# A change to a kernel

A Trainium2 kernel in raw Bass. Each change is traced through the code before it is run; then its result is given, and at the end why.

## The inputs

From the reference program:

~~~python
D_MODEL = 1024
BATCH = 1
SEQ = 512
DEPTH = 2
CHUNK = 64
D_MIX = D_MODEL
GDN_HEADS = 4
GDN_HEAD_DIM = 128
GDN_WIDTH = GDN_HEADS * GDN_HEAD_DIM
GDN_CONV = 4
CONV_WIDTH = D_MIX - GDN_WIDTH
CONV_KERNEL = 31
D_FF = 2816
NORM_EPS = 1e-6
Q0 = 0
K0 = Q0 + GDN_WIDTH
V0 = K0 + GDN_WIDTH
Z0 = V0 + GDN_WIDTH
A0 = Z0 + GDN_WIDTH
B0 = A0 + GDN_HEADS
G0 = B0 + GDN_HEADS
IN_COLS = G0 + 2 * CONV_WIDTH
kernel_name = "hybrid_gdn_conformer_conv_macaron"
_drawn_inputs = setup_inputs
def setup_inputs(seed: int = 0) -> dict:
    key = jax.random.key(seed)
    ks = jax.random.split(key, 24)
    L, D = DEPTH, D_MODEL
    nrm = lambda k, s, fan: jax.random.normal(k, s, jnp.float32) * (fan ** -0.5)
    gain = lambda k, s: 1.0 + 0.05 * jax.random.normal(k, s, jnp.float32)
    dt = jnp.exp(jax.random.uniform(ks[9], (L, GDN_HEADS), jnp.float32, math.log(1e-3), math.log(1e-1)))
    return {
        "x": jax.random.normal(ks[0], (BATCH, SEQ, D), jnp.float32),
        "ffn1_norm_pre": gain(ks[1], (L, D)),
        "ffn1_w_in": nrm(ks[2], (L, D, 2 * D_FF), D),
        "ffn1_w_out": nrm(ks[3], (L, D_FF, D), D_FF),
        "ffn1_norm_post": gain(ks[4], (L, D)),
        "mix_norm_pre": gain(ks[5], (L, D)),
        "mix_w_in": nrm(ks[6], (L, D, IN_COLS), D),
        "gdn_conv_w": nrm(ks[7], (L, GDN_CONV, 3 * GDN_WIDTH), GDN_CONV),
        "gdn_a_log": jnp.log(jax.random.uniform(ks[8], (L, GDN_HEADS), jnp.float32, 1.0, 16.0)),
        "gdn_dt_bias": dt + jnp.log(-jnp.expm1(-dt)),
        "gdn_out_norm": gain(ks[10], (L, GDN_HEAD_DIM)),
        "cm_dw_w": nrm(ks[11], (L, CONV_KERNEL, CONV_WIDTH), CONV_KERNEL),
        "cm_dw_b": 0.02 * jax.random.normal(ks[12], (L, CONV_WIDTH), jnp.float32),
        "cm_ln_g": gain(ks[13], (L, CONV_WIDTH)),
        "cm_ln_b": 0.02 * jax.random.normal(ks[14], (L, CONV_WIDTH), jnp.float32),
        "mix_w_out": nrm(ks[15], (L, D_MIX, D), D_MIX),
        "mix_norm_post": gain(ks[16], (L, D)),
        "ffn2_norm_pre": gain(ks[17], (L, D)),
        "ffn2_w_in": nrm(ks[18], (L, D, 2 * D_FF), D),
        "ffn2_w_out": nrm(ks[19], (L, D_FF, D), D_FF),
        "ffn2_norm_post": gain(ks[20], (L, D)),
        "block_norm": gain(ks[21], (L, D)),
    }
def setup_inputs(seed=0):
    import zlib
    import numpy as np
    out = dict(_drawn_inputs(seed))
    spreads = {}
    factors = {'cm_ln_b': 3.093}
    for name, (base, spread) in spreads.items():
        noise = np.random.default_rng([zlib.crc32(name.encode()), seed]).standard_normal(out[name].shape)
        drawn = base * np.exp(spread * noise) if base else spread * noise
        out[name] = __import__('jax').numpy.asarray(drawn.astype(out[name].dtype))
    for name, factor in factors.items():
        out[name] = (out[name] * factor).astype(out[name].dtype)
    return out
~~~

## The kernel

This version passes the check below. Parts that the changes do not touch are left out, as marked.

~~~python
from contextlib import ExitStack
import concourse.bass as bass
from concourse import mybir
F32 = mybir.dt.float32
F32R = mybir.dt.float32r
BF16 = mybir.dt.bfloat16
ALU = mybir.AluOpType
ACT = mybir.ActivationFunctionType
AX_X = mybir.AxisListType.X
P = 128
SLOTS = 4
EPS = 1e-6
class Steps:
    def __init__(self, eng, sem):
        self.eng, self.sem, self.n = eng, sem, 0
# ... lines 16 to 23 left out
def trunk_kernel(nc, x, ffn1_norm_pre, ffn1_w_in, ffn1_w_out, ffn1_norm_post, mix_norm_pre, mix_w_in,
# ... lines 25 to 27 left out
    L, D = ffn1_norm_pre.shape
    T = x.shape[1]
    FF = ffn1_w_out.shape[1]
# ... lines 31 to 34 left out
    CW = cm_dw_w.shape[2]
    KD = D // P
    KF = FF // P
    NC = T // P
# ... lines 39 to 42 left out
    IN_U = 2 * KF
    OUT_PARTS = [(0, 8), (8, 7), (15, 7)]
    FFN_U = IN_U + len(OUT_PARTS) * KD
    MIX_IN_U = 2 * CT + 4 * H
    MIX_U = MIX_IN_U + KD
    UNITS = 2 * FFN_U + MIX_U
    UBASE = [0, FFN_U + MIX_U]
# ... lines 50 to 56 left out
    NXS, NSQ, NST, NY, NP = 3 * KD, 7 * KD, 7, 3 * KD, 2 * KF
    GAINS = [ffn1_norm_pre, ffn1_norm_post, mix_norm_pre, mix_norm_post, ffn2_norm_pre, ffn2_norm_post,
             block_norm]
    G_F1PRE, G_F1POST, G_MPRE, G_MPOST, G_F2PRE, G_F2POST, G_BLOCK = range(0, 7 * KD, KD)
    C_QKV = 7 * KD
    C_DWB = C_QKV + GTAPS * 3 * H
    C_LNG, C_LNB, C_OUT = C_DWB + CT, C_DWB + 2 * CT, C_DWB + 3 * CT
    ROWS_A = C_OUT + 1
    ROWS_B = CTAPS * CT
    C_DW = ROWS_A
    NCONST = ROWS_A + ROWS_B
    assert ROWS_A <= P and ROWS_B <= P
    base = -(-nc.sbuf_base // 32) * 32
    XT_B = T * 4
    def at(name, shape, dt, offset):
        return nc.alloc_sbuf_tensor_at(name, shape, dt, offset=base + offset)
    o_x = 0
    o_xh = o_x + KD * XT_B
    o_xl = o_xh + KD * XT_B
# ... lines 76 to 79 left out
    o_tmp = o_h + 2 * KF * XT_B
    o_sq = o_tmp + 5 * XT_B
    o_rs = o_sq + 2 * XT_B
    o_c = o_rs + XT_B
    xt = at("xt", [P, KD, T], F32, o_x)
    xh = at("xh", [P, KD, T], F32R, o_xh)
    xl = at("xl", [P, KD, T], F32R, o_xl)
    yg = at("yg", [P, KD, T], F32, o_xh)
    raw = at("raw", [P, SLOTS, 8, P], F32, o_raw)
    wh = at("wh", [P, SLOTS, 8, P], F32R, o_wh)
    wl = at("wl", [P, SLOTS, 8, P], F32R, o_wl)
    hh = at("hh", [P, KF, T], F32R, o_h)
    hl = at("hl", [P, KF, T], F32R, o_h + KF * XT_B)
    gs = at("gs", [P, 2, T], F32, o_tmp)
    us = at("us", [P, 2, T], F32, o_tmp + 2 * XT_B)
    hf = at("hf", [P, T], F32, o_tmp + 4 * XT_B)
    acc = at("acc", [P, T], F32, o_tmp + 4 * XT_B)
    upd = at("upd", [P, 2, T], F32, o_tmp)
    sqr = at("sqr", [P, 2, T], F32, o_sq)
    rs = at("rs", [P, T], F32, o_rs)
# ... lines 100 to 105 stand in the diff
    kdec = at("kdec", [P, H, NC, P], F32, o_h + 8192)
    hig = at("hig", [P, H, T], F32R, o_h + 8192)
    qT = at("qT", [P, H, T], F32, o_h + 16384)
# ... lines 109 to 152 left out
    def const(name, shape, dt=F32, size=4):
        n = size
        for s in shape[1:]:
            n *= s
        t = at(name, shape, dt, co[0])
        co[0] += -(-n // 32) * 32
        return t
    ident = const("ident", [P, P])
# ... lines 161 to 166 left out
    identb = const("identb", [P, P], BF16, 2)
    never = const("never", [P, P], BF16, 2)
    call = const("call", [P, L, NCONST])
    hcall = const("hcall", [P, L, 2, H])
    wabr = const("wabr", [P, L, KD, 2 * H])
    wab = const("wab", [P, KD, 4 * H], F32R)
    gpre = const("gpre", [P, L, KD])
    rcol = const("rcol", [P, NC])
    rsq = const("rsq", [P, NC])
    rblk = const("rblk", [P, NC])
    sblk = const("sblk", [P, NC])
# ... lines 178 to 183 stand in the diff
    ctx = ExitStack()
    with ctx:
# ... lines 186 to 193 stand in the diff
            return ctx.enter_context(nc.semaphore(name))
        raw_full = [sem(f"raw_full{i}") for i in range(SLOTS)]
        added = [sem(f"added{i}") for i in range(SLOTS)]
        minus_hi = sem("minus_hi")
        hi_full, lo_full, unit_done = sem("hi_full"), sem("lo_full"), sem("unit_done")
# ... lines 199 to 211 stand in the diff
        y_done = sem("y_done")
        dve_step, pair_step = sem("dve_step"), sem("pair_step")
        mix_free = sem("mix_free")
# ... lines 215 to 236 left out
        kg_ready, wy_full, wy_ready = sem("kg_ready"), sem("wy_full"), sem("wy_ready")
        vn_full, vn_ready, o_full, o_free, su_full, s_ready = [
            sem(n) for n in ("vn_full", "vn_ready", "o_full", "o_free", "su_full", "s_ready")]
# ... lines 240 to 246 stand in the diff
            return 6 * l + max(l - 1, 0) + q + (1 if l >= 1 and q >= 1 else 0)
        def xsq_before(l, stage):
            return (3 * l + max(l - 1, 0) + stage + (1 if l >= 1 and stage >= 1 else 0)) * KD
        def xsum_before(l, stage):
            return xsq_before(l, stage) // KD * (KD - 1)
        def in_bank(b):
            return res[:, b, :] if b < 4 else pq[:, b - 4, :]
        first_bank = [[0, 2, 0] if l % 2 == 0 else [2, 0, 0] for l in range(L)]
        assert L <= 2
        def unit_bank(r, stage, l):
            return r if r in (4, 5) else (first_bank[l][stage] + (r if r < 4 else r - 6)) % 4
# ... lines 258 to 260 left out
        def turn_bank(k, g, l):
            return in_bank(head_bank(2 * g, l)) if k == 0 else res[:, 2 * g, :]
        def z_bank(n):
            return bc[:, :] if n == 0 else res[:, n % 2, :]
        def key_bank(h):
            return bc[:, :] if h % 2 else res[:, 1 + h, :]
        def y_bank(m, stage, l):
# ... lines 268 to 273 stand in the diff
            rows = [(0, G_ * KD, g[l].rearrange("(r p) -> r p", p=P)) for G_, g in enumerate(GAINS)]
            rows += [(0, C_QKV, gdn_conv_w[l].rearrange("k (r p) -> (k r) p", p=P)),
                     (0, C_DWB, cm_dw_b[l].rearrange("(r p) -> r p", p=P)),
# ... lines 277 to 282 left out
            eng.dma_start(hcall[:, l, 0, :], gdn_a_log[l:l + 1, :].broadcast_to([P, H])).then_inc(heads_sem, 16)
            eng.dma_start(hcall[:, l, 1, :], gdn_dt_bias[l:l + 1, :].broadcast_to([P, H])).then_inc(heads_sem, 16)
# ... lines 285 to 287 left out
        def _(sp):
            for c in range(NC):
                sp.dma_start(xin[:, c, :], x[0, c * P:(c + 1) * P, :]).then_inc(s_load, 16)
            def load(n, slot, src, l):
                sp.wait_ge(lo_full, l * UNITS + n + 1)
                sp.dma_start(raw[:, slot, 0:src.shape[1], :], src).then_inc(raw_full[slot], 16)
            for l in range(L):
                def ffn(f):
                    w_in = ffn_w[f][0].rearrange("l (k p) c -> l p k c", p=P)
                    w_out = ffn_w[f][1].rearrange("l (k p) c -> l p k c", p=P)
                    def two_pairs(i):
                        for q in range(2):
                            for half in range(2):
                                col = i * (2 * P) + (q * P + half * FF)
                                load(i * 4 + (UBASE[f] + 2 * q + half), 2 * q + half,
                                     w_in[l, :, :, bass.ds(col, P)], l)
                    first = f == 0 and l == 0
                    if first:
                        two_pairs(0)
                        for later in range(1, L):
# ... lines 308 to 313 stand in the diff
                                n = q * 3 + part
                                load(i * 12 + (UBASE[f] + IN_U + n), n % SLOTS,
                                     w_out[l, :, k0:k0 + nk, bass.ds(i * (4 * P) + q * P, P)], l)
# ... lines 317 to 319 left out
                for r in range(MIX_U):
# ... lines 321 to 329 left out
                    if r - SLOTS in ADDED:
                        sp.wait_ge(added[r % SLOTS], 16 * added_count(r - SLOTS, l))
                        sp.dma_start(raw[:, r % SLOTS, :, :], src).then_inc(raw_full[r % SLOTS], 16)
                    else:
# ... lines 334 to 343 stand in the diff
            pool.memset(ones[:], 1.0).then_inc(s_seed, 1)
            pool.memset(eps[:], EPS).then_inc(s_seed, 1)
            pool.memset(pmask[:], 1.0).then_inc(s_seed, 1)
            pool.wait_ge(s_seed, 4)
            pool.affine_select(out=ident[:], in_=ident[:], compare_op=ALU.not_equal, fill=1.0, base=0,
# ... lines 349 to 353 left out
            for n, s in enumerate(LEVELS[1:]):
# ... lines 355 to 368 left out
            pool.affine_select(out=fold[:], in_=fold[:], compare_op=ALU.not_equal, fill=1.0, base=0,
                               pattern=[[-1, 2 * H]], channel_multiplier=1).then_inc(s_mask, 1)
# ... lines 371 to 376 stand in the diff
                    pool.dma_start(wl[:, r % SLOTS, :, :].bitcast(F32), raw[:, r % SLOTS, :, :],
                                   accum_op=ALU.add).then_inc(added[r % SLOTS], 16)
        @block.tensor
        def _(pe):
            pe.sem_inc(unit_done, SLOTS)
            pe.wait_ge(s_mask, 3)
            pe.wait_ge(s_load, 16 * NC)
            def turn_constants(l, bank):
                pe.wait_ge(s_rows if l == 0 else s_rows2, 16 * 13 * max(l, 1))
                for which, n in ((0, ROWS_A), (1, ROWS_B)):
                    pe.transpose(bank[:, which * P:which * P + n], crows[0:n, l, which, :],
                                 ident[0:n, 0:n]).then_inc(s_cturn, 1)
            for k in range(KD):
                if k == 4:
                    turn_constants(0, pq[:, 0, :])
                if k >= 4:
                    pe.wait_ge(x_turned_b if k % 2 else x_turned, (k - 4) // 2 + 1)
# ... lines 394 to 400 left out
            def token_sums(src, at0=0, first=True, last=True):
                for c in range(NC):
                    mm = pe.matmul(stat[:, at0 + c:at0 + c + 1], src[:, c * P:(c + 1) * P], ones[:, 0:1],
                                   start=first and c == 0, stop=last, skip_group_check=True)
                return mm
            def x_sums(stage, l):
                pe.wait_ge(xsum, xsum_before(l, stage + 1))
                if stage == 0 and l > 0:
                    token_sums(acc[:], 0)
                    token_sums(accb[:], NC, first=False).then_inc(ssq_full, 1)
# ... lines 411 to 437 left out
            def first_units(u0, stage, stat_q, l):
                banks = [in_bank(unit_bank(n, stage, l)) for n in range(4)]
# ... lines 440 to 447 left out
                for k in range(KD if stage or l else 0):
# ... lines 449 to 455 left out
                    for n in range(3):
                        mm = pe.matmul(banks[n], wh[:, n, k, :], xl[:, k, :], start=False, stop=k == KD - 1)
                        if k == KD - 1:
                            mm.then_inc(unit_done, 1)
                pe.wait_ge(y_done, YB + (3 * l + stage) * KD)
                pe.wait_ge(lo_full, l * UNITS + (u0 + 3 + 1 + SLOTS))
# ... lines 462 to 464 left out
                mm.then_inc(unit_done, 1)
                for n in (4, 5):
                    pe.wait_ge(lo_full, l * UNITS + (u0 + n + 1 + SLOTS))
# ... lines 468 to 473 left out
                    mm.then_inc(unit_done, 1)
# ... lines 475 to 480 left out
            def weights(r, l):
                if r in ADDED:
                    pe.wait_ge(added[r % SLOTS], 16 * added_count(r, l))
                else:
                    pe.wait_ge(lo_full, l * UNITS + (MBASE + r + 1 + SLOTS))
            def in_unit(n, slot, bank, l, r=None):
                if r is None:
                    pe.wait_ge(lo_full, l * UNITS + n + (1 + SLOTS))
                else:
                    weights(r, l)
# ... lines 491 to 496 stand in the diff
                def pair(p, odd, free):
                    pe.wait_ge(pair_free, l * NP + f * KF + free)
                    for half in range(2):
                        in_unit(p * 2 + (u0 + half), 2 * odd + half, unit_bank(8 - 2 * odd + half, stage, l), l)
                pair(3, 1, 1)
                pair(4, 0, 2)
                with pe.Fori(0, (KF - 6) // 2) as i:
# ... lines 504 to 509 stand in the diff
                            pe.wait_ge(h_ready, l * NP + (f * KF + KF - 1))
                        pe.wait_ge(y_done, l * NY + i * 4 + (YB + stage * KD + q - 3))
                        for part, (k0, nk) in enumerate(OUT_PARTS):
                            n = 3 * q + part
                            pe.wait_ge(lo_full, l * UNITS + i * 12 + (u0 + IN_U + n + 1 + SLOTS))
                            for j in range(nk):
                                k = k0 + j
                                if q == 0 and k == KF - 1:
                                    pe.wait_ge(h_ready, l * NP + (f * KF + KF))
                                mm = tile(in_bank(y_bank(q, stage, l)), n % SLOTS, j, hh[:, k, :], hl[:, k, :], k == 0,
                                          k == KF - 1)
                            mm.then_inc(unit_done, 1)
                y_sums(stage, l)
                spread([1, 5][f], l)
            for l in range(L):
# ... lines 525 to 805 left out
                for m in range(KD):
                    if m >= 4:
                        pe.wait_ge(y_done, l * NY + (YB + KD + m - 3))
                        weights(MIX_IN_U + m, l)
                        mix_out(m, 0)
                    mix_out(m, 1).then_inc(unit_done, 1)
# ... lines 812 to 841 stand in the diff
                act.wait_ge(raw_full[slot], l * (16 * PER_SLOT) + _slot_count(n, slot))
                act.wait_ge(unit_done, l * UNITS + n + 1)
                act.activation(wh[:, slot, 0:nk, :], raw[:, slot, 0:nk, :], ACT.Copy).then_inc(hi_full, 1)
            def mixer_high(r, l):
                high(MBASE + r, r % SLOTS, 8, l)
                if r in ADDED:
                    act.activation(wl[:, r % SLOTS, :, :], raw[:, r % SLOTS, :, :], ACT.Copy,
                                   scale=-1.0).then_inc(minus_hi, 1)
            def _slot_count(n, slot):
                return (n - slot) * (16 // SLOTS) + 16
            def root(q, l, part=0):
                act.wait_ge(ssq_full, 6 * l + q + 1)
                act.activation(rsq[:], stat[:, 0:NC], ACT.Sqrt, bias=eps[:, 0:1], scale=1.0 / D).then_inc(root_ready, 1)
            def inputs(stage, gain, u0, l):
                for k in range(KD):
                    if stage == 0 and l == 0:
# ... lines 858 to 861 left out
                        act.wait_ge(x_turned_b if k % 2 else x_turned, k // 2 + 1)
                    else:
                        act.wait_ge(x_ready, l * NXR + ((stage - 1) * KD + k + 1))
                    act.activation(xh[:, k, :], xt[:, k, :], ACT.Copy, scale=gain[:, k:k + 1]).then_inc(xh_ready, 1)
# ... lines 866 to 869 left out
                for k in range(KD):
# ... lines 871 to 874 left out
                    act.activation(sqr[:, k % 2, :] if k else acc[:], xt[:, k, :], ACT.Square).then_inc(xsq_ready, 1)
                    if two:
                        g = call[:, l - 1, G_BLOCK + k:G_BLOCK + k + 1]
                        act.activation(sqb[:, k % 2, :] if k else accb[:], xt[:, k, :], ACT.Square,
                                       scale=g).then_inc(xsq_ready, 1)
# ... lines 880 to 882 left out
            def y_square(bank, m, stage, l):
                if m > 2:
                    act.wait_ge(ysum, l * NYQ + (stage * (KD - 2) + m - 2))
                act.activation(sqr[:, m % 2, :] if m else acc[:], res[:, bank, :], ACT.Square).then_inc(ysq_ready, 1)
            def y_scaled(bank, m, gain, l):
                act.activation(yg[:, m, :], res[:, bank, :], ACT.Copy,
                               scale=call[:, l, gain + m:gain + m + 1]).then_inc(y_done, 1)
# ... lines 890 to 893 left out
            def ffn(f, l):
                stage, u0 = 2 * f, UBASE[f]
                if f == 0:
                    if l == 1:
                        act.wait_ge(s_one, L - 1)
# ... lines 899 to 904 left out
                if f == 0 and l > 0:
                    act.wait_ge(block_ready, l)
                    act.activation(rsq[:], sblk[:], ACT.Sqrt, bias=eps[:, 0:1], scale=1.0 / D).then_inc(root_ready, 1)
                row_out([0, 4][f], 2 * f, l)
                def pair(p, odd, sizes=(8, 8), ahead=0):
                    for half in range(ahead, 2):
                        high(p * 2 + (u0 + 4 + half), 2 * odd + half, sizes[half], l)
                    act.wait_ge(gate_scaled, l * NP + f * KF + p + 1)
                    act.activation(gs[:, odd, :], gs[:, odd, :], ACT.Silu).then_inc(silu_done, 1)
                pair(0, 0, ahead=2)
                pair(1, 1, ahead=1)
                pair(2, 0)
                with act.Fori(0, (KF - 6) // 2) as i:
                    pair(i * 2 + 3, 1)
# ... lines 919 to 927 stand in the diff
                for m in range(KD):
                    for part in range(3):
# ... lines 930 to 936 stand in the diff
                        y_square(y_bank(m, stage, l), m, stage, l)
# ... lines 938 to 945 stand in the diff
            def odd_tile(k):
                act.wait_ge(s_xturn, k + 1)
                act.activation(xt[:, k, :], res[:, k % 4, :], ACT.Copy).then_inc(x_turned_b, 1)
            odd_tile(1)
            odd_tile(3)
            high(0, 0, 8, 0)
            odd_tile(5)
            odd_tile(7)
            for l in range(L):
# ... lines 955 to 960 left out
                def activate(n):
                    act.wait_ge(cv_ready, l * 3 * H + n + 1)
                    dst = (kT, vT, qT)[n // H][:, n % H, :]
                    act.activation(dst, cacc[:, n % 2, :], ACT.Silu).then_inc(act_kvqz, 1)
                    if n // H != 1:
                        act.wait_ge(act_kvqz, l * 4 * H + n + 1)
                        act.activation((ksqQ if n // H else ksqK)[:, n % H, :], dst, ACT.Square).then_inc(l2_sq, 1)
                def softplus():
# ... lines 969 to 974 left out
                    act.activation(gt["lnv"][:, 0:16], gt["na"][:, 0:16], ACT.Ln, bias=1.0).then_inc(ln_ready, 1)
# ... lines 976 to 993 left out
                for r in range(Z_U):
# ... lines 995 to 1018 left out
                    if n == 7:
                        act.wait_ge(sums_out, l + 1)
                        act.activation(gt["ss"][:, 0:16], sums[:, 32:48], ACT.Sqrt,
                                       bias=eps[:, 0:1]).then_inc(l2_root, 1)
# ... lines 1023 to 1037 left out
                def turned_tile(i):
# ... lines 1039 to 1044 left out
                    bank, dst, factor = (key_bank(h), kdec, "kd") if i >= H else (bc, vb, "ss")
                    for c in range(NC):
                        n = h * NC + c
                        ins = act.activation(dst[:, h, c, :], bank[:, c * P:(c + 1) * P], ACT.Copy,
                                             scale=gt[factor][:, n:n + 1])
# ... lines 1050 to 1111 left out
                def o_square(c):
                    act.wait_ge(o_free, l * NC + c + 1)
                    for h in range(H):
                        n = h * NC + c
                        ins = act.activation(osq[:, c % 2, h, :], on[:, h, c, :], ACT.Square,
                                             accum_out=gt["oss"][:, n:n + 1])
# ... lines 1118 to 1127 left out
                def keys_out(c):
                    act.wait_ge(wy_full, l * (NC - 1) + c)
                    act.activation(Wy[:, :, c, :], bc[:, :].rearrange("p (h t) -> p h t", h=H), ACT.Copy,
                                   scale=-1.0).then_inc(wy_ready, 1)
# ... lines 1132 to 1166 left out
                def u_square(t):
                    act.wait_ge(uc_ready, l * CT + t + 1)
                    act.activation(glu[:, t, PADC:], u[:, t, :], ACT.Square).then_inc(usq_ready, 1)
# ... lines 1170 to 1181 left out
                act.activation(rsq[:], stat[:, 0:NC], ACT.Sqrt, bias=eps[:, 0:1],
                               scale=1.0 / CW).then_inc(uroot, 1)
                for t in range(CT):
                    act.wait_ge(un_ready, l * CT + t + 1)
                    act.activation(u[:, t, :], u[:, t, :], ACT.Silu, bias=call[:, l, C_LNB + t:C_LNB + t + 1],
                                   scale=call[:, l, C_LNG + t:C_LNG + t + 1]).then_inc(us_ready, 1)
                    act.wait_ge(us_ready, l * CT + t + 1)
                    act.activation(hic[:, t, :], u[:, t, :], ACT.Copy).then_inc(uh_ready, 1)
                for m in range(KD):
                    if m < KD - 1:
                        high(MBASE + MIX_IN_U + m + SLOTS, m % SLOTS, 8, l)
                    else:
                        act.wait_ge(unit_done, l * UNITS + (MBASE + MIX_U + SLOTS))
                    if m < KD - 1:
                        y_square(m % 4, m, 1, l)
                        y_scaled(m % 4, m, G_MPOST, l)
                    else:
# ... lines 1199 to 1221 stand in the diff
            dve.sem_inc(lo_full, SLOTS)
            dve.wait_ge(s_seed, 4)
            def even_tile(k):
                dve.wait_ge(s_xturn, k + 1)
                dve.tensor_copy(xt[:, k, :], res[:, k % 4, :]).then_inc(x_turned, 1)
            def constants(l, which, bank):
                n, at0 = ((ROWS_A, 0), (ROWS_B, ROWS_A))[which]
                dve.wait_ge(s_cturn, 2 * l + 2)
                dve.tensor_copy(call[:, l, at0:at0 + n], bank[:, which * P:which * P + n]).then_inc(s_cc, 1)
            def half_gains(l):
                dve.wait_ge(s_cc, 4 * l + 2)
                for g in (G_F1POST, G_F2POST):
                    dve.tensor_scalar(call[:, l, g:g + KD], call[:, l, g:g + KD], 0.5, None,
                                      ALU.mult).then_inc(s_cc, 1)
            def later_constants():
# ... lines 1237 to 1241 left out
                for l in range(1, L):
                    dve.tensor_tensor(gpre[:, l, :], call[:, l, G_F1PRE:G_F1PRE + KD],
                                      call[:, l - 1, G_BLOCK:G_BLOCK + KD], ALU.mult).then_inc(s_one, 1)
# ... lines 1245 to 1249 left out
            def row(q, l, col):
                dve.wait_ge(root_ready, rows_before(l, q) + 1)
                dve.reciprocal(col[:], rsq[:]).then_inc(col_ready, 1)
            def block_rows(l):
                dve.wait_ge(root_ready, rows_before(l, 0) + 1)
# ... lines 1255 to 1260 left out
            def weight_low(n, slot, nk, l):
                dve.wait_ge(hi_full, l * UNITS + n + 1)
                dve.tensor_tensor(wl[:, slot, 0:nk, :], raw[:, slot, 0:nk, :],
                                  wh[:, slot, 0:nk, :].bitcast(F32), ALU.subtract).then_inc(lo_full, 1)
# ... lines 1265 to 1275 left out
            def x_sum(stage, u0, l):
                two = stage == 0 and l > 0
                for k in range(1, KD):
                    if k == KD - 1:
                        weight_low(u0 + SLOTS, 0, 8, l)
                    for b, (sums, squares) in enumerate(((acc, sqr), (accb, sqb))[:1 + two]):
                        at0 = xsq_before(l, stage)
# ... lines 1283 to 1286 left out
            def update(k, stage, l):
                n = stage * KD + k
                if k > 1:
                    dve.wait_ge(x_ready, l * NXR + (n - 1))
                if k == KD - 1:
                    dve.wait_ge(y_done, YB + l * NY + n + 1)
                dve.tensor_tensor(upd[:, k % 2, :], yg[:, k, :], bc[:, :], ALU.mult).then_inc(upd_ready, 1)
                dve.wait_ge(upd_ready, l * NXR + n + 1)
                dve.tensor_tensor(xt[:, k, :], xt[:, k, :], upd[:, k % 2, :], ALU.add).then_inc(x_ready, 1)
# ... lines 1296 to 1321 left out
            def ffn(f, l):
                u0 = UBASE[f]
# ... lines 1324 to 1329 left out
                def pair(p, odd, r, sizes=(8, 8), ahead=0):
                    dve.sem_clear(pair_step)
                    ps = Steps(dve, pair_step)
                    n = p * 2 + (u0 + SLOTS)
                    dve.wait_ge(unit_done, l * UNITS + n + 1)
                    dve.tensor_tensor(gs[:, odd, :], in_bank(unit_bank(r, 2 * f, l)), rs[:], ALU.mult).then_inc(gate_scaled, 1)
                    if ahead < 1:
                        weight_low(n, 2 * odd, sizes[0], l)
                    dve.wait_ge(unit_done, l * UNITS + n + 2)
                    dve.tensor_tensor(us[:, odd, :], in_bank(unit_bank(r + 1, 2 * f, l)), rs[:], ALU.mult).then_inc(pair_free, 1)
                    dve.wait_ge(pair_free, l * NP + f * KF + p + 1)
                    dve.wait_ge(silu_done, l * NP + f * KF + p + 1)
                    ps.link(dve.tensor_tensor(hf[:], gs[:, odd, :], us[:, odd, :], ALU.mult))
                    ps.link(dve.tensor_scalar(hh[:, p, :], hf[:], 1.0, None, ALU.mult))
                    dve.tensor_tensor(hl[:, p, :], hf[:], hh[:, p, :].bitcast(F32), ALU.subtract).then_inc(h_ready, 1)
                    if ahead < 2:
                        weight_low(n + 1, 2 * odd + 1, sizes[1], l)
                dve.wait_ge(rs_ready, l * 3 + (2 * f + 1))
                pair(0, 0, 0, ahead=2)
                pair(1, 1, 2, ahead=1)
                pair(2, 0, 4)
                if f == 0 and l == 0:
                    dve.wait_ge(s_mask, 3 + 2 * 6)
                    later_constants()
                with dve.Fori(0, (KF - 6) // 2) as i:
                    pair(i * 2 + 3, 1, 6)
# ... lines 1356 to 1363 stand in the diff
                    dve.wait_ge(wab_ready, l * 2 + 1)
                    dve.tensor_tensor(wab[:, :, 2 * H:4 * H], wabr[:, l], wab[:, :, 0:2 * H].bitcast(F32),
                                      ALU.subtract).then_inc(wab_ready, 1)
                dve.wait_ge(h_ready, l * NP + (f + 1) * KF)
                if f == 0 and l > 0:
                    dve.wait_ge(bc_full, rows_before(l, 0) + 2)
                for m in range(KD):
# ... lines 1371 to 1377 stand in the diff
                    y_sum(m, 2 * f, l)
                row([1, 5][f], l, rcol)
            for l in range(L):
# ... lines 1381 to 1384 left out
                stage_inputs(1, call[:, l, G_MPRE:G_MPRE + KD], MBASE, l)
                weight_low(MBASE + 1 + SLOTS, 1, 8, l)
# ... lines 1387 to 1655 left out
                def u_centred(t):
                    dve.tensor_tensor(u[:, t, :], u[:, t, :], bc[:, :], ALU.subtract).then_inc(uc_ready, 1)
# ... lines 1658 to 1676 left out
                dve.reciprocal(rcol[:], rsq[:]).then_inc(udiag, 1)
                dve.wait_ge(uvbc_full, l + 1)
                dve.wait_ge(uc_ready, l * CT + CT)
                for t in range(CT):
                    dve.tensor_tensor(u[:, t, :], u[:, t, :], bc[:, :], ALU.mult).then_inc(un_ready, 1)
# ... lines 1682 to 1685 left out
                for m in range(KD):
                    if m < KD - 1:
                        weight_low(MBASE + MIX_IN_U + m + SLOTS, m % SLOTS, 8, l)
                    y_sum(m, 1, l)
# ... lines 1690 to 1713 stand in the diff
        "mix_w_out", "mix_norm_post", "ffn2_norm_pre", "ffn2_w_in", "ffn2_w_out", "ffn2_norm_post", "block_norm"]
def kernel(**inputs):
    import numpy as _np
# ... lines 1717 to 1729 left out
~~~

## The check

Each version is built for the chip and then run in the instruction-level simulator with its race detector on. The run must end, and the outputs must be finite and agree with the reference within bounds. A version can fail by a data race, a semaphore race, a deadlock, NaN or inf, wrong values, a read of memory that it has not written, or a refusal by the build. The simulator fills memory that was never written with NaN and refuses most reads of bytes that still belong to an earlier tile.

## Change 1, to the kernel above

~~~diff
--- before.py
+++ after.py
@@ -100,6 +100,10 @@
     sqb = at("sqb", [P, 2, T], F32, o_tmp + 2 * XT_B)
     accb = at("accb", [P, T], F32, o_rs)
     xin = at("xin", [P, NC, D], F32, o_h)
+    yrow = at("yrow", [P, NC, D], F32, o_xh)
+    xrow = at("xrow", [P, NC, D], F32, o_xl)
+    grow = at("grow", [P, 2, D], F32, o_tmp)
+    spare = at("spare", [P, D], F32, o_sq)
     kT = at("kT", [P, H, T], F32, o_h)
     vT = at("vT", [P, H, T], F32, o_h + 8192)
     kg = at("kg", [P, H, NC, P], F32, o_h)
@@ -178,6 +182,8 @@
     warm = const("warm", [P, 1])
     rmix = const("rmix", [P, NC])
     eps = const("eps", [P, 1])
+    eps4 = const("eps4", [P, 1])
+    yss, yroot, yrec, xss, xroot, xrec = [const(n, [P, NC]) for n in ("yss", "yroot", "yrec", "xss", "xroot", "xrec")]
     YB = 4
     crows = at("crows", [P, L, 2, P], F32, o_h + NC * D * 4)
     assert base + co[0] <= nc.sbuf_usable_end, (base + co[0], nc.sbuf_usable_end)
@@ -186,8 +192,8 @@
         def psum(name, shape):
             return ctx.enter_context(nc.psum_tensor(name, shape, F32))
         res = psum("res", [P, 4, T])
-        stat = psum("stat", [P, T])
-        bc = psum("bc", [P, T])
+        sb = psum("sb", [P, 2, T])
+        stat, bc = sb[:, 0, :], sb[:, 1, :]
         pq = psum("pq", [P, 2, T])
         turned = [pq[:, 0, :], pq[:, 1, :], bc[:, :], stat[:, :]]
         def sem(name):
@@ -199,13 +205,13 @@
         s_load, s_rows, s_heads = sem("s_load"), sem("s_rows"), sem("s_heads")
         s_mask, s_seed, s_cc = sem("s_mask"), sem("s_seed"), sem("s_cc")
         s_rows2, s_heads2 = sem("s_rows2"), sem("s_heads2")
-        s_one, x_turned_b, xpair = sem("s_one"), sem("x_turned_b"), sem("xpair")
+        s_one, x_turned_b = sem("s_one"), sem("x_turned_b")
         S_CC = 4 * L
         s_xturn, s_cturn, s_negA = sem("s_xturn"), sem("s_cturn"), sem("s_negA")
         x_turned, upd_ready = sem("x_turned"), sem("upd_ready")
         x_ready, xh_ready, xs_ready = sem("x_ready"), sem("xh_ready"), sem("xs_ready")
         xsq_ready, ysq_ready, xsum, ysum = sem("xsq_ready"), sem("ysq_ready"), sem("xsum"), sem("ysum")
-        block_ready, xg_ready = sem("block_ready"), sem("xg_ready")
+        block_ready = sem("block_ready")
         ssq_full, root_ready, col_ready, bc_full = sem("ssq_full"), sem("root_ready"), sem("col_ready"), sem("bc_full")
         rs_ready = sem("rs_ready")
         gate_scaled, pair_free, silu_done, h_ready = sem("gate_scaled"), sem("pair_free"), sem("silu_done"), sem("h_ready")
@@ -240,7 +246,12 @@
         qs_full, oq_ready, oss_ready, oroot, orecip, on_ready, on_late, ot_full, gm_ready, gh_ready = [
             sem(n) for n in ("qs_full", "oq_ready", "oss_ready", "oroot", "orecip", "on_ready", "on_late", "ot_full",
                              "gm_ready", "gh_ready")]
-        y_turn, y_first, y_second, s_out = sem("y_turn"), sem("y_first"), sem("y_second"), sem("s_out")
+        s_eps4, s_gain, s_out = sem("s_eps4"), sem("s_gain"), sem("s_out")
+        rows_done, rows_sq, rows_root, rows_rec, rows_gained = [
+            sem(n) for n in ("rows_done", "rows_sq", "rows_root", "rows_rec", "rows_gained")]
+        xrow_turned, xrow_ready, xrow_sq, xrow_root, xrow_rec, xrow_gained, row_out_ready = [
+            sem(n) for n in ("xrow_turned", "xrow_ready", "xrow_sq", "xrow_root", "xrow_rec", "xrow_gained",
+                             "row_out_ready")]
         NXR = 3 * KD
         NYQ = 3 * (KD - 2)
         def rows_before(l, q):
@@ -268,6 +279,12 @@
             return m % 4 if stage == 1 else (first_bank[l][stage] + 2 + m) % 4
         def pre_gain(l):
             return gpre[:, l, :] if l else call[:, 0, G_F1PRE:G_F1PRE + KD]
+        HELD = 4
+        def row_banks(c):
+            return (pq[:], sb[:], res[:, 2:4, :], res[:, 0:2, :])[c]
+        def one_row(banks):
+            return banks.rearrange("p b t -> p (b t)")
+        assert first_bank[L - 1][2] == 0
         ffn_w = [(ffn1_w_in, ffn1_w_out), (ffn2_w_in, ffn2_w_out)]
         block = ctx.enter_context(nc.Block())
         def load_constants(eng, l, rows_sem, heads_sem):
@@ -308,6 +325,16 @@
                             load_constants(sp, later, s_rows2, s_heads2)
                     with sp.Fori(int(first), KF // 2) as i:
                         two_pairs(i)
+                    if f == 1 and l == L - 1:
+                        for k in range(KF):
+                            sp.wait_ge(lo_full, l * UNITS + UBASE[f] + IN_U + k + 1)
+                            sp.dma_start(raw[:, k % SLOTS, :, :].rearrange("p a b -> p (a b)"),
+                                         ffn2_w_out[l, k * P:(k + 1) * P, :]).then_inc(raw_full[k % SLOTS], 16)
+                            if k == KF // 2:
+                                sp.wait_ge(h_ready, L * NP)
+                                for n, g in enumerate((ffn2_norm_post, block_norm)):
+                                    sp.dma_start(grow[:, n, :], g[l:l + 1, :].broadcast_to([P, D])).then_inc(s_gain, 16)
+                        return
                     with sp.Fori(0, KD // 4) as i:
                         for q in range(4):
                             for part, (k0, nk) in enumerate(OUT_PARTS):
@@ -334,10 +361,11 @@
                         load(MBASE + r, r % SLOTS, src, l)
                 ffn(1)
             for c in range(NC):
-                sp.wait_ge(y_first, c + 1)
-                sp.wait_ge(y_second, c + 1)
-                sp.dma_start(out[0, c * P:(c + 1) * P, :], xin[:, c, :]).then_inc(s_out, 16)
-            sp.wait_ge(s_out, 16 * NC)
+                for half in range(2):
+                    cols = slice(half * T, (half + 1) * T)
+                    sp.wait_ge(row_out_ready, 2 * c + half + 1)
+                    sp.dma_start(out[0, c * P:(c + 1) * P, cols], xin[:, c, cols]).then_inc(s_out, 16)
+            sp.wait_ge(s_out, 16 * NC * 2)
         @block.gpsimd
         def _(pool):
             pool.memset(ident[:], 0.0).then_inc(s_seed, 1)
@@ -371,6 +399,7 @@
             pool.wait_ge(s_mask, 3 + 2 * 6 + 3)
             pool.affine_select(out=fold[:], in_=fold[:], compare_op=ALU.not_equal, fill=1.0, base=-2 * H,
                                pattern=[[-1, 2 * H]], channel_multiplier=1).then_inc(s_mask, 1)
+            pool.memset(eps4[:], 4 * EPS).then_inc(s_eps4, 1)
             for l in range(L):
                 for n, r in enumerate(ADDED):
                     pool.wait_ge(minus_hi, l * len(ADDED) + n + 1)
@@ -491,6 +520,45 @@
                 for k in range(KD):
                     mm = tile(in_bank(bank), slot, k, xh[:, k, :], xl[:, k, :], k == 0, k == KD - 1)
                 mm.then_inc(unit_done, 1)
+            def row_tile(c, k):
+                tokens = slice(c * P, (c + 1) * P)
+                for j, (h, w) in enumerate(((hh, wh), (hh, wl), (hl, wh))):
+                    for half in range(2):
+                        mm = pe.matmul(row_banks(c)[:, half, :], h[:, k, tokens],
+                                       w[:, k % SLOTS, 4 * half:4 * half + 4, :].rearrange("p a b -> p (a b)"),
+                                       start=k == 0 and j == 0, stop=k == KF - 1 and j == 2)
+                return mm
+            def turn_row(c, banks):
+                for k in range(KD):
+                    mm = pe.transpose(one_row(banks)[:, k * P:(k + 1) * P], xt[:, k, c * P:(c + 1) * P], ident[:])
+                mm.then_inc(xrow_turned, 1)
+            def rows_out(u1):
+                at0 = (L - 1) * UNITS + u1 + SLOTS
+                for k in range(KF - HELD):
+                    pe.wait_ge(lo_full, at0 + k + 1)
+                    pe.wait_ge(h_ready, (L - 1) * NP + KF + k + 1)
+                    for c in range(NC):
+                        if k == 0 and c >= 2:
+                            pe.wait_ge(pair_free, (L - 1) * NP + 2 * KF - 3 + c)
+                        mm = row_tile(c, k)
+                    mm.then_inc(unit_done, 1)
+                for c in range(NC):
+                    for k in range(KF - HELD, KF):
+                        if c == 0:
+                            pe.wait_ge(lo_full, at0 + k + 1)
+                            pe.wait_ge(h_ready, (L - 1) * NP + KF + k + 1)
+                        mm = row_tile(c, k)
+                        if (c, k) == (NC - 1, KF - HELD + 1):
+                            pe.wait_ge(xrow_ready, 1)
+                            turn_row(3, row_banks(0))
+                            pe.wait_ge(rows_sq, 3)
+                            pe.wait_ge(rows_gained, 3)
+                            turn_row(2, row_banks(2))
+                    mm.then_inc(rows_done, 1)
+                    if c in (1, 2):
+                        pe.wait_ge(rows_sq, c)
+                        pe.wait_ge(rows_gained, c)
+                        turn_row(c - 1, row_banks(c - 1))
             def ffn(f, l):
                 stage, u0 = 2 * f, UBASE[f]
                 first_units(u0, stage, [0, 4][f], l)
@@ -504,6 +572,9 @@
                     pair(i * 2 + 5, 1, i * 2 + 4)
                     pair(i * 2 + 6, 0, i * 2 + 5)
                 pair(KF - 1, 1, KF - 2)
+                if f == 1 and l == L - 1:
+                    rows_out(u0 + IN_U)
+                    return
                 with pe.Fori(0, KD // 4) as i:
                     for q in range(4):
                         if q == 0:
@@ -812,30 +883,6 @@
                 y_sums(1, l)
                 spread(3, l)
                 ffn(1, l)
-            def pair_sums(p):
-                pe.wait_ge(xpair, p + 1)
-                token_sums((sqr, sqb)[p % 2][:, 0, :], first=p == 0, last=p == KD // 2 - 1).then_inc(ssq_full, 1)
-            for k in range(KD):
-                pe.wait_ge(xg_ready, k + 1)
-                for c in range(NC):
-                    if k < 4:
-                        dst = res[:, c, k * P:(k + 1) * P]
-                    else:
-                        if c >= 2:
-                            continue
-                        dst = pq[:, c, (k - 4) * P:(k - 3) * P]
-                    pe.transpose(dst, yg[:, k, c * P:(c + 1) * P], ident[:])
-                if k % 2 == 0 and k:
-                    pair_sums(k // 2 - 1)
-            pair_sums(KD // 2 - 1)
-            pe.wait_ge(x_ready, L * NXR)
-            for k in range(4, KD):
-                mm = pe.transpose(bc[:, (k - 4) * P:(k - 3) * P], yg[:, k, (NC - 2) * P:(NC - 1) * P], ident[:])
-            mm.then_inc(y_turn, 1)
-            pe.wait_ge(root_ready, rows_before(L, 0) + 1)
-            for k in range(4, KD):
-                mm = pe.transpose(stat[:, (k - 4) * P:(k - 3) * P], yg[:, k, (NC - 1) * P:], ident[:])
-            mm.then_inc(y_turn, 1)
         @block.scalar
         def _(act):
             def high(n, slot, nk, l):
@@ -919,9 +966,14 @@
                     pair(i * 2 + 4, 0)
                 pair(KF - 3, 1)
                 part = [n for _, n in OUT_PARTS]
-                pair(KF - 2, 0, (part[0], part[1]))
-                pair(KF - 1, 1, (part[2], part[0]))
+                last = f == 1 and l == L - 1
+                pair(KF - 2, 0, (8, 8) if last else (part[0], part[1]))
+                pair(KF - 1, 1, (8, 8) if last else (part[2], part[0]))
                 act.activation(warm[:], eps[:], ACT.Sqrt)
+                if last:
+                    for k in range(SLOTS, KF):
+                        high(u0 + IN_U + k, k % SLOTS, 8, l)
+                    return
                 if f == 0 and l == 0:
                     act.wait_ge(s_cc, S_CC)
                 gain = [G_F1POST, G_F2POST][f]
@@ -930,7 +982,7 @@
                         v = 3 * m + part + 4
                         if v < 3 * KD:
                             high(u0 + IN_U + v, v % SLOTS, OUT_PARTS[v % 3][1], l)
-                        elif v < 3 * KD + 3 and not (f == 1 and l == L - 1):
+                        elif v < 3 * KD + 3:
                             high(u0 + IN_U + v, v % SLOTS, 8, l)
                     act.wait_ge(unit_done, l * UNITS + (u0 + IN_U + 3 * m + 3 + SLOTS))
                     if m < KD - 1:
@@ -938,8 +990,7 @@
                         y_scaled(y_bank(m, stage, l), m, gain, l)
                     else:
                         y_last(gain, stage, [1, 5][f], l)
-                if not (f == 1 and l == L - 1):
-                    high(u0 + FFN_U + 3, 3, 8, l)
+                high(u0 + FFN_U + 3, 3, 8, l)
             load_constants(act, 0, s_rows, s_heads)
             act.sem_inc(y_done, YB)
             act.wait_ge(s_mask, 3)
@@ -1199,23 +1250,28 @@
                         y_last(G_MPOST, 1, 3, l)
                 high(MBASE + MIX_U + 3, 3, 8, l)
                 ffn(1, l)
-            def last_square(k):
-                if k >= 4:
-                    act.wait_ge(ssq_full, 6 * L + k // 2 - 1)
-                act.activation((sqr, sqb)[k // 2 % 2][:, k % 2, :], xt[:, k, :], ACT.Square).then_inc(xsq_ready, 1)
-            for k in range(KD):
-                act.wait_ge(x_ready, L * NXR - KD + k + 1)
-                if k == KD - 1:
-                    last_square(k)
-                act.activation(yg[:, k, :], xt[:, k, :], ACT.Copy,
-                               scale=call[:, L - 1, G_BLOCK + k:G_BLOCK + k + 1]).then_inc(xg_ready, 1)
-                if k < KD - 1:
-                    last_square(k)
-            act.wait_ge(ssq_full, 6 * L + KD // 2)
-            act.activation(rsq[:], stat[:, 0:NC], ACT.Sqrt, bias=eps[:, 0:1], scale=1.0 / D).then_inc(root_ready, 1)
-            act.wait_ge(block_ready, L)
-            for c in range(NC):
-                act.activation(xin[:, c, 0:T], res[:, c, :], ACT.Copy, scale=rblk[:, c:c + 1]).then_inc(y_first, 1)
+            def row_root(c):
+                act.wait_ge(rows_done, c + 1)
+                act.activation(spare[:], one_row(row_banks(c)), ACT.Square,
+                               accum_out=yss[:, c:c + 1]).then_inc(rows_sq, 1)
+                act.wait_ge(rows_sq, c + 1)
+                act.activation(yroot[:, c:c + 1], yss[:, c:c + 1], ACT.Sqrt, bias=eps4[:, 0:1],
+                               scale=4.0 / D).then_inc(rows_root, 1)
+            def block_root(c, n):
+                act.wait_ge(xrow_ready, n)
+                act.activation(spare[:], xrow[:, c, :], ACT.Square, accum_out=xss[:, c:c + 1]).then_inc(xrow_sq, 1)
+                act.wait_ge(xrow_sq, n)
+                act.activation(xroot[:, c:c + 1], xss[:, c:c + 1], ACT.Sqrt, bias=eps[:, 0:1],
+                               scale=1.0 / D).then_inc(xrow_root, 1)
+            act.wait_ge(s_eps4, 1)
+            row_root(0)
+            row_root(1)
+            block_root(0, 1)
+            row_root(2)
+            block_root(1, 2)
+            block_root(2, 3)
+            row_root(3)
+            block_root(3, 4)
         @block.vector
         def _(dve):
             st = Steps(dve, dve_step)
@@ -1356,8 +1412,13 @@
                     pair(i * 2 + 4, 0, 8)
                 pair(KF - 3, 1, 6)
                 part = [n for _, n in OUT_PARTS]
-                pair(KF - 2, 0, 8, (part[0], part[1]))
-                pair(KF - 1, 1, 6, (part[2], part[0]))
+                last = f == 1 and l == L - 1
+                pair(KF - 2, 0, 8, (8, 8) if last else (part[0], part[1]))
+                pair(KF - 1, 1, 6, (8, 8) if last else (part[2], part[0]))
+                if last:
+                    for k in range(SLOTS, KF):
+                        weight_low(u0 + IN_U + k, k % SLOTS, 8, l)
+                    return
                 if f == 0:
                     dve.wait_ge(s_heads if l == 0 else s_heads2, 16 * 3 * max(l, 1))
                     dve.tensor_copy(wab[:, :, 0:2 * H], wabr[:, l]).then_inc(wab_ready, 1)
@@ -1371,7 +1432,7 @@
                     for v in range(3 * m + 4, 3 * m + 7):
                         if v < 3 * KD:
                             weight_low(u0 + IN_U + v, v % SLOTS, OUT_PARTS[v % 3][1], l)
-                        elif v < 3 * KD + 3 and not (f == 1 and l == L - 1):
+                        elif v < 3 * KD + 3:
                             weight_low(u0 + IN_U + v, v % SLOTS, 8, l)
                     if f == 0 and l > 0:
                         block_scale(m, l)
@@ -1690,24 +1751,46 @@
                 row(3, l, rcol)
                 stage_inputs(2, call[:, l, G_F2PRE:G_F2PRE + KD], UBASE[1], l)
                 ffn(1, l)
-            dve.wait_ge(bc_full, rows_before(L - 1, 5) + 1)
-            def pair_sum(p):
-                b = (sqr, sqb)[p % 2]
-                dve.wait_ge(xsq_ready, xsq_before(L, 0) + 2 * p + 2)
-                dve.tensor_tensor(b[:, 0, :], b[:, 0, :], b[:, 1, :], ALU.add).then_inc(xpair, 1)
-            for k in range(KD):
-                update(k, 2, L - 1)
-                if k % 2 == 0 and k:
-                    pair_sum(k // 2 - 1)
-            pair_sum(KD // 2 - 1)
-            dve.wait_ge(root_ready, rows_before(L, 0) + 1)
-            dve.reciprocal(rblk[:], rsq[:]).then_inc(block_ready, 1)
-            dve.wait_ge(block_ready, L)
-            dve.wait_ge(ssq_full, 6 * L + KD // 2)
-            for c, turned_half in enumerate((pq[:, 0, :], pq[:, 1, :], bc[:, :], stat[:, :])):
-                if c >= NC - 2:
-                    dve.wait_ge(y_turn, c - NC + 3)
-                dve.tensor_scalar(xin[:, c, T:2 * T], turned_half, rblk[:, c:c + 1], None, ALU.mult).then_inc(y_second, 1)
+            def row_gained(c):
+                dve.wait_ge(rows_done, c + 1)
+                dve.tensor_tensor(yrow[:, c, :], one_row(row_banks(c)), grow[:, 0, :], ALU.mult).then_inc(rows_gained, 1)
+            def row_factor(c):
+                dve.wait_ge(rows_root, c + 1)
+                dve.reciprocal(yrec[:, c:c + 1], yroot[:, c:c + 1]).then_inc(rows_rec, 1)
+            def row_added(c, n, banks):
+                dve.wait_ge(xrow_turned, (1, 2, 4, 3)[c])
+                dve.wait_ge(rows_gained, c + 1)
+                dve.wait_ge(rows_rec, c + 1)
+                dve.scalar_tensor_tensor(xrow[:, c, :], yrow[:, c, :], yrec[:, c:c + 1], one_row(banks), ALU.mult,
+                                         ALU.add).then_inc(xrow_ready, 1)
+                dve.wait_ge(xrow_ready, n)
+                dve.tensor_tensor(xin[:, c, :], xrow[:, c, :], grow[:, 1, :], ALU.mult).then_inc(xrow_gained, 1)
+            def row_scaled(c, n):
+                dve.wait_ge(xrow_root, n)
+                dve.reciprocal(xrec[:, c:c + 1], xroot[:, c:c + 1]).then_inc(xrow_rec, 1)
+                dve.wait_ge(xrow_rec, n)
+                dve.wait_ge(xrow_gained, n)
+                for half in range(2):
+                    cols = slice(half * T, (half + 1) * T)
+                    dve.tensor_scalar(xin[:, c, cols], xin[:, c, cols], xrec[:, c:c + 1], None,
+                                      ALU.mult).then_inc(row_out_ready, 1)
+            dve.wait_ge(s_gain, 32)
+            row_gained(0)
+            row_factor(0)
+            row_gained(1)
+            row_factor(1)
+            row_added(0, 1, row_banks(0))
+            row_scaled(0, 1)
+            row_gained(2)
+            row_factor(2)
+            row_added(1, 2, row_banks(1))
+            row_scaled(1, 2)
+            row_added(2, 3, row_banks(2))
+            row_scaled(2, 3)
+            row_gained(3)
+            row_factor(3)
+            row_added(3, 4, row_banks(0))
+            row_scaled(3, 4)
     return nc
 _INS = ["x", "ffn1_norm_pre", "ffn1_w_in", "ffn1_w_out", "ffn1_norm_post", "mix_norm_pre", "mix_w_in",
         "gdn_conv_w", "gdn_a_log", "gdn_dt_bias", "gdn_out_norm", "cm_dw_w", "cm_dw_b", "cm_ln_g", "cm_ln_b",
~~~

### Trace

1. Hunks in order.
 - New views: `yrow` on `o_xh`, `xrow` on `o_xl`, `grow` on `o_tmp`, `spare` on `o_sq`.
 - New constants: `eps4` and six [P, NC] columns.
 - PSUM: `stat` and `bc` become halves of `sb`.
 - Semaphores: `xpair`, `xg_ready`, `y_turn`, `y_first`, `y_second` go; fourteen new ones arrive.
 - `HELD`, `row_banks`, `one_row` and an assert are added.
 - SP: 22 row loads of `ffn2_w_out` for the last FFN, the gain loads, and output by halves.
 - Pool: `eps4` memset.
 - PE: `row_tile`, `turn_row`, `rows_out`; the final transposes go.
 - ACT: sizes (8, 8), 18 `high` calls, `row_root`, `block_root`.
 - DVE: matching `weight_low` calls, then gain, add and scale per token block.

2. Sizes. KD=8, KF=22, NC=4, XT_B=2048. `yrow` and `xrow` take 16384 bytes, equal to `KD * XT_B`. `grow` takes 8192, which is `gs` plus `us`. `spare` takes 4096, which is `sqr`. Constants grow by 7*32 = 224 bytes; the total cannot be formed because offsets are left out. PSUM stays 4+2+2 = 8 banks. Nine semaphores are added net; the full list is not printed.

3. Unit numbers. FFN_U = 44+24 = 68, MIX_U = 24+8 = 32, so UBASE[1] = 100 and UNITS = 168. Row unit k is 144+k, with slot k % 4. SP waits `lo_full` for 144+k+1 beyond the layer base. With the seed of 4, this means unit 144+k-4 has been lowered, so the raw slot is free. Pair 20 prepares k=0,1 in slots 0,1 and pair 21 prepares k=2,3 in slots 2,3, at full size 8. `_slot_count` adds 16 per reuse and matches one DMA per unit.

4. Does the reduced `unit_done` count starve `high`? PE increments for k=0..17. `high` for k=21 waits for units through 144+17. The last slot reuse is therefore met exactly. The held units 18..21 occupy slots 2,3,0,1 and nothing replaces them.

5. SP after k=11 waits `h_ready` for L*NP = 88. Its preceding wait needs unit k=7 lowered, which DVE issues after pair 21, so there is no cycle. At 88, `hf` has been formed through `ps.link` from `gs` and `us`, and `silu_done` has been waited for. The `grow` DMA may overwrite them. DVE waits `s_gain` for 32, the full count of two DMAs.

6. Banks at k=0. In layer 1, stage 2, `first_bank` is 0, so odd pairs use res 0,1 and even pairs res 2,3. For c=2 PE waits 44+44-3+2 = 87, covering pair 20. For c=3 it waits 88, covering pair 21. The pq banks were last read in pair 2, already behind the earlier `pair_free` waits. `bc` was consumed before `rs_ready`, and `stat` before the root; the DVE wait on `rs_ready` precedes pair 0.

7. Arithmetic. `row_tile` uses lhsT `h[:, k, tokens]` [128,128] and moving [128,512], giving tokens by model columns in one bank. The three terms hi*hi, hi*lo, lo*hi start only at k=0, j=0, in a separate bank per half. `yrec` = 1/sqrt(4*ss/D + 4*EPS), half the inverse RMS. It replaces the 0.5 of `half_gains`, and `grow` holds the unhalved gain. Adding `xt` transposed and multiplying by the block gain and `xrec` matches the removed result.

8. PE against readers. After c=1, PE waits `rows_sq` 1 and `rows_gained` 1, then transposes block 0 into pq. After c=2 it waits for 2 and fills sb. During c=3, after k=19, it waits `xrow_ready` 1, fills pq with block 3 (`xrow_turned` 3), waits for 3 and 3, and fills res 2,3 with block 2 (`xrow_turned` 4). The table `(1, 2, 4, 3)` matches. The open group is in res 0,1. The Trainium skill's PSUM page says `first_mm` clears only its own bank, so those sums survive.

9. Can the waits form a ring? DVE reaches `row_added(0)` after `rows_done` 2 and needs the transpose after c=1, which needs only first reads. `xrow_ready` 1 follows. `row_gained(2)` needs c=2 finished, and `rows_root` 3 comes after `block_root(0)`, already enabled. `row_added(1)` needs turn 2. `row_added(2)` needs turn 4, whose conditions are `xrow_ready` 1 and counts of 3. `row_added(3)` comes last. ACT's order follows the same counts, so every wait is met.

10. Overlays. `xin` covers 16384 bytes at `o_h`, which is `hh` tiles 0..7. DVE writes it while PE continues c=2,3, but those trips read tiles 18..21 from byte 36864, and `hl` begins at 45056. `rows_done` 1 follows all k<18 products. It also follows all uses of `xh` and `xl`, so `yrow` and `xrow` are safe. `spare` rewrites on ACT are separated by `rows_sq` and `xrow_sq`.

11. Operands. `scalar_tensor_tensor` has one PSUM input, and its scalar and other input are in SBUF from partition 0. `row_gained` has one PSUM input. ACT writes `spare` in SBUF. All are legal. Accumulated columns are read after `rows_sq` or `xrow_sq`, reciprocals after `rows_rec` or `xrow_rec`. Output waits run 1..8 in c order and `s_out` reaches 128.

12. `row_root(c)` on ACT and `row_gained(c)` on DVE both start at `rows_done` c+1 and both read `row_banks(c)`. Does that count as a race? Neither writes PSUM, so no value depends on their order; PE waits for both. The Trainium skill says on silicon even two reads of one bank and quadrant by different engines collide. Nothing orders this pair. It is a true hardware hazard whenever the two reads overlap; whether the check's detector reports read against read is not shown by the printed lines.

13. Weighing. Counts, banks, overlays and arithmetic close. The riskiest overlay, `xin` over `hh`, is closed by `dve.wait_ge(rows_done, c + 1)` together with `HELD = 4`. The one open item is the two-reader access of step 12, which would surface as B if bank conflicts between reads are reported. A detector of conflicting accesses normally needs a write, so a pass is the likelier forecast, with B the main alternative.

Verdict before the run: it passes the check (chance of passing: 66 in 100).

### Result

The version failed with a data race.

~~~text
PsumBankConflict: PSUM bank conflict (core 0): Activation READ(pq) and the earlier DVE READ(pq) both use PSUM bank 6, partitions 0-31, and nothing orders them: the earlier instruction is DVE instruction #1588 and engine Activation is only synchronized with DVE instructions through #1587.
Prior Instruction I-12293 : DVE TensorTensor wait:S[rows_done]>=1 out=[dt.float32@yrow_68_set:[[4096, 128], [1, 1024]]] in=[dt.float32@pq_set:[[1024, 128], [1, 1024]], dt.float32@grow_70_set:[[2048, 128], [1, 1024]]] op=AluOpType.mult  update:S[rows_gained]++1
Current Instruction I-9461 : ACT Activation wait:S[rows_done]>=1 out=[dt.float32@spare_71_set:[[1024, 128], [1, 1024]], dt.float32@yss_150_set:[[4, 128], [1, 1]]] in=[dt.float32@pq_set:[[1024, 128], [1, 1024]], 0, 1, 0] func=ActivationFunctionType.Square  update:S[rows_sq]++1
~~~

## Trying a fix

Step 12 found it: Activation's Square (`row_root(0)`) and DVE #1588 (`row_gained(0)`) both read `pq`, bank 6, behind `rows_done` >= 1 alone. All four blocks need one reader ordered after the other; a `rows_sq` wait in `row_gained` covers them all.

~~~diff
--- before.py
+++ after.py
@@ -1754,4 +1754,5 @@
             def row_gained(c):
                 dve.wait_ge(rows_done, c + 1)
+                dve.wait_ge(rows_sq, c + 1)
                 dve.tensor_tensor(yrow[:, c, :], one_row(row_banks(c)), grow[:, 0, :], ALU.mult).then_inc(rows_gained, 1)
             def row_factor(c):
~~~

Each gain multiply now follows the completed Square on its banks, and PE already waits for both reads before refilling them. The new waits form no ring: `row_root(2)` needs `xrow_ready` 1, `row_root(3)` needs 3, and DVE issues those adds before `row_gained(2)` and `row_gained(3)`. No count or space changes. What remains is a second fault, in values or overlays, that the first message hid. Chance of passing: 87 in 100.

The patched version passed the check.

The run confirms that with `rows_sq` awaited in `row_gained` the version passes the whole check; the patched version was not run on a chip. This cures the fault: the two reads of a block are now ordered, not hidden. It gives up the overlap of Square and gain multiply within a block. Ordering `row_root` behind `rows_gained` would be the other place to mend. No second fault showed.

## Why change 1 failed

The rule comes from the message and from the Trainium skill's PSUM page: two engines on one bank and 32-partition quadrant must be ordered, two reads included. Before the change, the output tail kept them apart: ACT read `res[:, c, :]` while DVE read `pq`, `bc` and `stat`. A chip would be harmed whenever the two reads overlap, as their shared start makes likely: colliding reads raise `PSUM_COLLISION` and mostly return wrong data.

The trace in hindsight. Steps 12 and 13 went wrong. Step 12 found the exact pair and the shared wait, and cited the skill's statement that two reads collide. It nevertheless said that "no value depends on their order", although the same page reports wrong data from colliding reads. Step 13 then assumed that "A detector of conflicting accesses normally needs a write" and forecast a pass. Nothing printed supported that; the rule cited in step 12 pointed the other way.

The recounted bank order, `pair_free` 87 and 88, the 224 bytes and the nine net semaphores hold. The trace named no second fault, and the patched version showed none.

To carry over. When a change lets two different engines access the same PSUM bank and 32-partition quadrant, check that something orders the two accesses, even where both only read.
